# A change to a kernel

A Trainium2 kernel in Tile. Each change is traced through the code before it is run; then its result is given, and at the end why.

## The inputs

From the reference program:

~~~python
D_MODEL = 1024
BATCH = 1
SEQ = 512
DEPTH = 1
D_RNN = D_MODEL // 2
RNN_BLOCKS = 8
RNN_BLOCK = D_RNN // RNN_BLOCKS
CONV_WIDTH = 4
LRU_C = 8.0
N_HEADS = 8
HEAD_DIM = 64
N_KV = 2
REP = N_HEADS // N_KV
D_ATT = N_HEADS * HEAD_DIM
CMP_LEN = 32
CMP_STRIDE = 16
CMP_HIDDEN = 256
SLC_BLOCK = 64
SLC_TOPK = 16
WINDOW = 512
Q_BLOCK = 64
D_FF = 4 * D_MODEL
EPS = 1e-6
NEG = -1e30
FORCED = 1e4
kernel_name = 'hybrid_rglru_nsa_block'
_drawn_inputs = setup_inputs
def setup_inputs(seed: int = 0) -> dict:
    key = jax.random.key(seed)
    ks = jax.random.split(key, 32)
    L = DEPTH
    f32 = jnp.float32
    def nrm(k, shape, scale):
        return jax.random.normal(k, shape, f32) * scale
    def gain(k, n):
        return 1.0 + 0.05 * jax.random.normal(k, (L, n), f32)
    d_in = 2 * D_RNN + D_ATT + 6 * N_KV * HEAD_DIM + 3 * N_HEADS
    u = jax.random.uniform(ks[31], (L, D_RNN), f32, minval=0.9, maxval=0.999)
    a0 = u ** (1.0 / LRU_C)
    lam = jnp.log(a0) - jnp.log1p(-a0)
    return {
        'x': nrm(ks[0], (BATCH, SEQ, D_MODEL), 1.0),
        'c': nrm(ks[1], (BATCH, D_MODEL), 1.0),
        'ada_w': nrm(ks[2], (L, D_MODEL, 6 * D_MODEL), 0.1 * D_MODEL ** -0.5),
        'ada_b': nrm(ks[3], (L, 6 * D_MODEL), 0.01),
        'pre_norm_mix': gain(ks[4], D_MODEL),
        'w_in': nrm(ks[5], (L, D_MODEL, d_in), D_MODEL ** -0.5),
        'conv_w': nrm(ks[6], (L, CONV_WIDTH, D_RNN), CONV_WIDTH ** -0.5),
        'conv_b': nrm(ks[7], (L, D_RNN), 0.01),
        'lru_wa': nrm(ks[8], (L, RNN_BLOCKS, RNN_BLOCK, RNN_BLOCK), RNN_BLOCK ** -0.5),
        'lru_ba': nrm(ks[9], (L, D_RNN), 0.01),
        'lru_wx': nrm(ks[10], (L, RNN_BLOCKS, RNN_BLOCK, RNN_BLOCK), RNN_BLOCK ** -0.5),
        'lru_bx': nrm(ks[11], (L, D_RNN), 0.01),
        'lru_lambda': lam,
        'cmp_pos_k': nrm(ks[12], (L, CMP_LEN, HEAD_DIM), 0.1),
        'cmp_w1_k': nrm(ks[13], (L, CMP_LEN * HEAD_DIM, CMP_HIDDEN), (CMP_LEN * HEAD_DIM) ** -0.5),
        'cmp_w2_k': nrm(ks[14], (L, CMP_HIDDEN, HEAD_DIM), CMP_HIDDEN ** -0.5),
        'cmp_pos_v': nrm(ks[15], (L, CMP_LEN, HEAD_DIM), 0.1),
        'cmp_w1_v': nrm(ks[16], (L, CMP_LEN * HEAD_DIM, CMP_HIDDEN), (CMP_LEN * HEAD_DIM) ** -0.5),
        'cmp_w2_v': nrm(ks[17], (L, CMP_HIDDEN, HEAD_DIM), CMP_HIDDEN ** -0.5),
        'norm_rnn_out': gain(ks[18], D_RNN),
        'norm_att_out': gain(ks[19], D_ATT),
        'w_out': nrm(ks[20], (L, D_RNN + D_ATT, D_MODEL), (D_RNN + D_ATT) ** -0.5),
        'post_norm_mix': gain(ks[21], D_MODEL),
        'pre_norm_mlp': gain(ks[22], D_MODEL),
        'w_ff1': nrm(ks[23], (L, D_MODEL, D_FF), D_MODEL ** -0.5),
        'w_ff2': nrm(ks[24], (L, D_FF, D_MODEL), D_FF ** -0.5),
        'post_norm_mlp': gain(ks[25], D_MODEL),
    }
def setup_inputs(seed=0):
    import zlib
    import numpy as np
    out = dict(_drawn_inputs(seed))
    spreads = {}
    factors = {'lru_ba': 47.487, 'lru_bx': 31.379, 'cmp_pos_k': 8.0}
    for name, (base, spread) in spreads.items():
        noise = np.random.default_rng([zlib.crc32(name.encode()), seed]).standard_normal(out[name].shape)
        drawn = base * np.exp(spread * noise) if base else spread * noise
        out[name] = __import__('jax').numpy.asarray(drawn.astype(out[name].dtype))
    for name, factor in factors.items():
        out[name] = (out[name] * factor).astype(out[name].dtype)
    return out
~~~

## The kernel

This version passes the check below. Parts that the changes do not touch are left out, as marked.

~~~python
from contextlib import ExitStack
import concourse.bass as bass
import concourse.tile as tile
from concourse import mybir
F32 = mybir.dt.float32
F32R = mybir.dt.float32r
I32 = mybir.dt.int32
AF = mybir.ActivationFunctionType
ALU = mybir.AluOpType
PSUM = bass.MemoryType.PSUM
P = 128
S = 512
D = 1024
NT = 4
KD = 8
DFF = 4096
NF = DFF // P
NEG = -1e30
BIG = 3e38
# ... lines 20 to 26 stand in the diff
PART_BUFS = 4
SYNC = 0.17
TABLES = {AF.Exp: ("exp",), AF.Tanh: ("exp", "sigmoid", "gelu"), AF.Sigmoid: ("sigmoid",), AF.Sqrt: ("sqrt",),
          AF.Gelu_apprx_tanh: ("gelu",)}
DMA_LAT = 2.0
class Clocks:
# ... lines 33 to 39 left out
    def tile(self, pool, tag, bufs, shape, dtype, name):
        t = pool.tile(shape, dtype, tag=tag, bufs=bufs, name=name)
        key = t.tensor.name
        ring = self.slots.setdefault((id(pool), tag), [])
        if len(ring) < bufs:
            self.base[key] = 0.0
        else:
            old = ring.pop(0)
            self.base[key] = self.last(old)
            self.boxes.pop(old, None)
        ring.append(key)
        return t
# ... lines 52 to 69 left out
    def ready(self, *aps):
        r = 0.0
        for ap in aps:
            p0, p1, lo, hi = self.box(ap)
            for b in self.boxes.get(ap.tensor.name, ()):
                if b[0] < p1 and p0 < b[1] and b[2] < hi and lo < b[3]:
                    r = max(r, b[4])
        return r
    def issue(self, eng, cost, outs, ins):
# ... lines 79 to 95 left out
        done = end + (DMA_LAT if eng == "dma" else 0.0)
# ... lines 97 to 108 left out
    def mm(self, out, lhs, rhs, start, stop):
        n = out.free_size()
        fast = 1 if rhs.dtype == F32R and n >= 256 else 4
        self.issue("pe", n * fast / 2400 + 0.002, [out], [lhs, rhs])
        self.nc.tensor.matmul(out, lhs, rhs, start=start, stop=stop)
    def turn(self, out, src, ident):
        self.issue("pe", out.free_size() / 1175, [out], [src])
        self.nc.tensor.transpose(out, src, ident)
    def act(self, out, src, func, scale=1.0, bias=0.0, accum_out=None):
        ins = [src] + [a for a in (scale, bias) if not isinstance(a, float)]
        outs = [out] + ([accum_out] if accum_out is not None else [])
        cost = 0.05 + out.free_size() / 1200 + 0.043 * (src.space != PSUM) + 0.05 * (len(ins) + len(outs) - 2)
        if func in TABLES and self.table not in TABLES[func]:
            self.table = TABLES[func][0]
            self.free["act"] += 1.3
        self.issue("act", cost, outs, ins)
        kw = {} if accum_out is None else {"accum_out": accum_out}
        self.nc.scalar.activation(out, src, func, scale=scale, bias=bias, **kw)
# ... lines 127 to 144 left out
    def dve(self, what, out, *args, **kw):
        self.elem("dve", what, out, *args, **kw)
    def pool(self, what, out, *args, **kw):
        self.elem("pool", what, out, *args, **kw)
    def load(self, out, src):
        self.free["dge"] = max(self.free["dge"], 0.0) + 0.47
        self.free["dma"] = max(self.free["dma"], self.free["dge"])
        self.issue("dma", out.free_size() * out.shape[0] * 4 / 360000.0, [out], [src])
        self.nc.sync.dma_start(out, src)
class Stream:
    def __init__(self, gen):
        self.gen, self.want, self.done = gen, None, False
        self.advance()
    def ready(self):
        return float("inf") if self.done else self.want()
    def advance(self):
        try:
# ... lines 162 to 168 stand in the diff
        r = [s.ready() for s in lead]
        k = next((i for i, v in enumerate(r) if v <= now + 0.02), None)
        if k is None:
            k = min(range(len(r)), key=lambda i: r[i]) if r else None
# ... lines 173 to 183 stand in the diff
                    break
                s.advance()
class Weights:
    def __init__(self, clk, pool):
        self.clk, self.pool, self.jobs, self.index = clk, pool, [], {}
        self.loaded, self.parts, self.raw_live, self.part_live = {}, {}, [], []
        self.l = self.s = 0
        self.done = False
    def add(self, name, n, loads, split=True):
        self.index[name] = len(self.jobs)
        self.jobs.append((name, n, loads, split))
# ... lines 195 to 200 left out
    def ready(self):
        a = self.action()
        if a == "load":
            return 0.0
        if a is None:
            return float("inf")
        name, n, _, split = self.jobs[self.s]
        if not split:
            return 0.0
        c = self.clk
        return max(c.ready(self.loaded[name][:, :n]), c.slot(self.pool, "hi", PART_BUFS),
                   c.slot(self.pool, "lo", PART_BUFS), min(c.free["act"], c.free["dve"]))
    def load(self):
        name, _, loads, _ = self.jobs[self.l]
        raw = self.clk.tile(self.pool, "raw", RAW_BUFS, [P, 1024], F32, f"raw_{name}")
        for view, src in loads:
            self.clk.load(view(raw), src)
        self.loaded[name] = raw
        self.raw_live.append(name)
        self.l += 1
    def split(self):
        name, n, _, split = self.jobs[self.s]
        raw = self.loaded[name]
# ... lines 224 to 234 left out
    def advance(self):
        getattr(self, self.action())()
# ... lines 237 to 249 left out
def split_f32(c, hi, lo, src):
    n = hi.free_size()
    sb = src.space != PSUM
    if c.free["act"] + n / 1200 + 0.05 <= c.free["dve"] + n / (1900 if sb else 930) or not sb:
        c.act(hi, src, AF.Copy)
    else:
        c.dve("tensor_copy", hi, src)
    if sb and max(c.free["pool"], c.ready(hi)) + n / 450 < max(c.free["dve"], c.ready(hi)) + n / 930 + 0.1:
        c.pool("tensor_sub", lo, src, hi.bitcast(F32))
    else:
        c.dve("tensor_sub", lo, src, hi.bitcast(F32))
# ... lines 261 to 267 stand in the diff
    ctx = ExitStack()
    x, out = x[0], out[0]
    ada_w, w_in, w_out, w_ff1, w_ff2 = ada_w[0], w_in[0], w_out[0], w_ff1[0], w_ff2[0]
    count = [0]
    def nm(s):
        count[0] += 1
        return f"{s}_{count[0]}"
    const = ctx.enter_context(tc.tile_pool(name="const", bufs=1))
    wts = ctx.enter_context(tc.tile_pool(name="wts", bufs=1))
# ... lines 277 to 279 left out
    mp = mp_ctx.enter_context(tc.tile_pool(name="mp", bufs=1))
# ... lines 281 to 286 left out
    events = set()
    INF = float("inf")
    def bank(tag):
        return clk.tile(psum, tag, banks[tag], [P, 512], F32, nm(tag))
    def bank_free(tag):
        return clk.slot(psum, tag, banks[tag])
    def small(pl, tag, bufs, shape, dtype=F32):
# ... lines 294 to 299 stand in the diff
        v = t.rearrange("p a b -> p (a b)")[:, :2048].rearrange("p (a b) -> p a b", a=2)
        return [v[:, 0, :], v[:, 1, :]]
# ... lines 302 to 308 stand in the diff
        else:
            dve("tensor_copy", out, src)
    def tok(t):
        return slice(t * P, (t + 1) * P)
    def half(n):
        return slice(n * 512, n * 512 + 512)
# ... lines 315 to 321 stand in the diff
    load(vec1[V_PM:V_PM + 8, :], rows(pre_norm_mix))
    load(vec1[V_AB:V_AB + 48, :], rows(ada_b))
    xt = []
    for h in range(2):
        xt += halves(r8())
    ident = const.tile([P, P], F32, name="ident")
# ... lines 328 to 331 left out
    ones = const.tile([P, P], F32, name="ones")
# ... lines 333 to 349 left out
    cols = const.tile([P, 64], F32, name="cols")
    dve("tensor_copy", cols, pv1[:, :64])
    sil = const.tile([P, 8], F32, name="sil")
    cc = cols[:, V_C:V_C + 8]
    act(sil, cc, AF.Exp, scale=-1.0)
# ... lines 355 to 357 left out
    ab1 = const.tile([P, 48], F32, name="ab1")
# ... lines 359 to 370 left out
    V = [mp.tile([P, 4, 64], F32, name=f"V{t}") for t in range(NT)]
    VC = [mp.tile([32, 64], F32, name=f"VC{g}") for g in range(2)]
    attT = mp.tile([P, 4, 512], F32, name="attT")
    eg1 = [mp.tile([P, 3, 2, 4], F32, name=f"eg{t}") for t in range(NT)]
    hh = [hp.tile([P, 512], F32R, name=f"hh{k}") for k in range(KD)]
    hl = [hp.tile([P, 512], F32R, name=f"hl{k}") for k in range(KD)]
    W = Weights(clk, wts)
# ... lines 378 to 400 stand in the diff
        for n in range(2):
            for k2 in range(2):
                r0 = hf_ * 512 + k2 * 256
                W.add(f"o{hf_}{n}{k2}", 1024, [(lambda r: r.rearrange("p (k c) -> p k c", k=2),
                                               w_out[r0:r0 + 256, half(n)].rearrange("(k p) c -> p k c", p=P))])
    for f in range(NF):
        column_job(f"f{f}", w_ff1, f * P)
    for f in range(NF):
        W.add(f"d{f}", 1024, [(lambda r: r, w_ff2[tok(f), :])])
    def norm_x(t):
        ss = scol()
        act(ar_tile(), xt[t], AF.Square, accum_out=ss)
        rstd_of(ss, D)
        dve("tensor_scalar", xt[t], xt[t], ss, None, op0=ALU.mult)
    def ada_load(j, kh):
        w = p_tile()[:, :1024]
        wv = w.rearrange("p (k s q) -> p k s q", k=4, s=2)
        for s in range(2):
            src = ada_w[kh * 512:(kh + 1) * 512, s * D + j * P:s * D + (j + 1) * P]
            load(wv[:, :, s, :], src.rearrange("(k p) q -> p k q", p=P))
# ... lines 421 to 427 stand in the diff
                dve("tensor_scalar", acc, src, sil[:, 0:1], None, op0=ALU.mult)
            else:
                dve("scalar_tensor_tensor", acc, src, sil[:, k:k + 1], acc, op0=ALU.mult, op1=ALU.add)
        return acc
    accs = {}
    def prep_h(j, at):
        acc = accs.pop(j)
        pt = bank("tp")
        for t in range(NT):
            turn(pt[:, tok(t)], xt[t][:, tok(j)], ident)
        ps = bank("tp")
# ... lines 439 to 444 left out
        hf = pt_tile(F32)
        act(hh[j], pt, AF.Identity, bias=sa[:, 0:1], scale=sa[:, 1:2])
        act(hf, pt, AF.Identity, bias=sa[:, 0:1], scale=sa[:, 1:2])
# ... lines 448 to 452 left out
    wave = [bank("f"), bank("f"), bank("s"), bank("s"), bank("s"), bank("pv")]
    def first_wave():
        at = {0: [ada_load(0, 0)]}
# ... lines 456 to 459 left out
        at[1] = [ada_load(1, kh) for kh in range(2)]
# ... lines 461 to 469 left out
        at[2] = [ada_load(2, kh) for kh in range(2)]
        accs[1] = ada_chain(at[1], None, 0)
        prep_h(0, at)
        for j in range(KD):
# ... lines 474 to 478 left out
            if not last:
                if j + 2 < KD:
                    W.load()
                if j + 3 < KD:
                    at[j + 3] = [ada_load(j + 3, kh) for kh in range(2)]
                W.split()
                prep_h(j + 1, at)
                for n in range(6):
                    mm(wave[n], wgt[1][:, sl[n]], hh[j], False, False)
# ... lines 488 to 494 stand in the diff
            if j == 1:
                load(vec2[V_CB:V_CB + 4, :], rows(conv_b))
                load(vec2[V_BA:V_BA + 4, :], rows(lru_ba))
# ... lines 498 to 503 stand in the diff
            if j >= 5:
                while W.action() == "load" and W.l < KD + 3:
                    W.load()
                if j < 7:
                    W.split()
# ... lines 509 to 514 left out
    def q_evac(n, ps):
        for e in range(2):
            h = 2 * n + e
            act(Q[h][0:64, :], ps[64 * e:64 * e + 64, :], AF.Copy, scale=2.0 ** (h + 1) / 8.0)
        for e in range(2):
            h = 2 * n + e
            dve("scalar_tensor_tensor", Q[h][64:128, :], ps[64 * e:64 * e + 64, :], 2.0 ** (h + 1) / 8.0,
                Q[h][0:64, :].bitcast(F32), op0=ALU.mult, op1=ALU.subtract)
    def k_evac(ps, which):
        later = []
        for g in range(2):
# ... lines 526 to 530 left out
            k2 = K2[g][:, c0:c0 + 512].rearrange("p (a b) -> p a b", b=P)
# ... lines 532 to 534 left out
        for k2, src, k1 in later:
            for rs in (slice(0, 64), slice(64, 128)):
                dve("tensor_sub", k2[rs], src, k1[rs].bitcast(F32))
    kk = r8().rearrange("p a b -> p (a b)")[:, :2048].rearrange("p (v g t) -> p v g t", v=2, g=2)
    def kk_evac(v, on_dve):
        for g in range(2):
            for par in range(2):
                dst = kk[64 * par:64 * par + 64, v, g, 0:512 - par]
                src = wave[2 + v][64 * g:64 * g + 64, par:512]
                if on_dve:
# ... lines 545 to 551 stand in the diff
    cmt = mp.tile([P, 768], F32, name="cmt")
# ... lines 553 to 564 stand in the diff
                    src = kk[:, v, g, 16 * lh:16 * lh + 496].rearrange("p (c l two) -> p l c two", l=8,
                                                                      two=2)[:, :, :, 0]
                    p0 = V_PK + 16 * v + 8 * lh
                    pb = col2[:, p0:p0 + 8].unsqueeze(2).to_broadcast([P, 8, 31])
                    dve("tensor_add", blk[:, v, 8 * lh:8 * lh + 8, 32 * g:32 * g + 31], src, pb)
        events.add("blk")
# ... lines 571 to 579 stand in the diff
            yield lambda: max(W.when(name), clk.ready(hh[k], hl[k]), bank_free("f") if k == 0 else 0.0)
            if k == 0:
                w, ps = W.get(name), bank("f")
            mm3(ps, (w[0][:, tok(k)], w[1][:, tok(k)]), (hh[k], hl[k]), k == 0, k == KD - 1)
        W.drop(name)
# ... lines 585 to 591 stand in the diff
                    ps = bank(tag)[:, :280]
                wb = W.get(f"v{k // 3}")
                sl = slice((k % 3) * 280, (k % 3) * 280 + 280)
                mm(ps, hh[k][:, tok(t)], wb[0][:, sl], k == 0, False)
                mm(ps, hh[k][:, tok(t)], wb[1][:, sl], False, False)
                mm(ps, hl[k][:, tok(t)], wb[0][:, sl], False, k == KD - 1)
                if t == NT - 1 and k in (2, 5, 7):
                    W.drop(f"v{k // 3}")
            src = ps[:, :256].rearrange("p (a b) -> p a b", b=64)
            act(V[t], src, AF.Copy)
# ... lines 602 to 607 stand in the diff
            if l4 == 0:
                ph = bank("f")
            rv = W.get(f"c{v}{l4}").rearrange("p (l j) -> p l j", l=4)
            for l in range(4):
                ll = 4 * l4 + l
                mm(ph[:64, :256], blk[:, v, ll, :], rv[:, l, :], ll == 0, ll == 15)
            W.drop(f"c{v}{l4}")
# ... lines 615 to 617 left out
    def compress_out(hids):
# ... lines 619 to 632 left out
        pc2 = bank("tp")
        for g in range(2):
            for a in range(2):
                mm(pc2[:32, 64 * g:64 * g + 64], hidT[:, 1, a, 32 * g:32 * g + 32], w2t[:, 1, a, 0:64], a == 0, a == 1)
        for g in range(2):
            act(VC[g], pc2[:32, 64 * g:64 * g + 64], AF.Copy)
        events.add("vc")
# ... lines 640 to 684 stand in the diff
        yt = halves(r8()) + halves(r8())
        late["y"] = yt
        for n in range(2):
            for t in range(NT):
                for k in range(4):
                    nmw = f"o0{n}{k // 2}"
                    yield lambda: max(W.when(nmw), clk.ready(late["rh"][k], late["rl"][k]),
# ... lines 692 to 703 left out
        for t in range(NT):
            for n in range(2):
                for k in range(4):
# ... lines 707 to 712 left out
                    wk = [w[z][:, half(k % 2)] for z in range(2)]
                    mm3(ps, (Q[k][:, tok(t)], Q[4 + k][:, tok(t)]), wk, k == 0, k == 3)
                    if t == NT - 1 and k % 2:
                        W.drop(nmw)
                dve("scalar_tensor_tensor", yt[t][:, half(n)], ps, late["ra"][t], yt[t][:, half(n)],
                    op0=ALU.mult, op1=ALU.add)
            events.add(f"y{t}")
# ... lines 720 to 759 stand in the diff
            for e in range(2):
                load(wbt[64 * e:64 * e + 64, m, :, 64 * e:64 * e + 64],
                     w[0].rearrange("(c two) i j -> two i c j", two=2)[e])
        yield after("blk")
        lam = col2[:, V_LAM:V_LAM + 4]
        nl, e_, s_, s2, po, res = (sp[:, k, :] for k in range(6))
        dve("tensor_scalar", nl, lam, -1.0, None, op0=ALU.mult)
# ... lines 767 to 784 left out
        for ct in range(4):
            yield after(f"x{ct}", lambda: clk.ready(rnn["xpad"][:, ct, 3:515]))
            xpad = rnn["xpad"]
            if ct == 0:
                xc = rnn["xc"] = r8()
# ... lines 790 to 792 left out
            for j in range(3):
                yield lambda: 0.0
                k = V_CW + 4 * j + ct
                dve("scalar_tensor_tensor", o, xpad[:, ct, j:j + 512], col2[:, k:k + 1], o,
                    op0=ALU.mult, op1=ALU.add)
        events.add("xc")
        yield after("ri")
# ... lines 800 to 813 stand in the diff
            dve("scalar_tensor_tensor", o, rt[:, ct, :512], 1.0, tt[:, ct, :512], op0=ALU.add, op1=ALU.mult)
            yield lambda: 0.0
            dve("tensor_scalar", o, o, -1.0, 1.0, op0=ALU.mult, op1=ALU.add)
        yield lambda: clk.free["act"]
        for ct in range(4):
            act(tt[:, ct, :512], tt[:, ct, :512], AF.Sqrt)
        for ct in range(4):
# ... lines 821 to 823 left out
            pool("tensor_mul", o, o, it[:, ct, :512])
        for ct in range(4):
            yield lambda: clk.ready(tt[:, ct, :512])
            dve("tensor_tensor_scan", it[:, ct, :512], at[ct], tt[:, ct, :512], 0.0, op0=ALU.mult, op1=ALU.add)
        yield after("g", lambda: clk.free["act"])
        gt = rnn["g"]
        for ct in range(4):
# ... lines 831 to 846 stand in the diff
            for ct in range(4):
                mm(ps[:, t:t + 1], sq[ct][:, tok(t)], ones[:, 0:1], ct == 0, ct == 3)
        r = scol(4)
        dve("tensor_copy", r, ps[:, 0:4])
# ... lines 851 to 876 stand in the diff
            return [(384, 288)]
        if i == 1:
            return [(256, 288), (K_W, 256)]
# ... lines 880 to 885 left out
    def att_scores():
        for u, (g, i, pair) in enumerate(units):
            base = 128 * (3 - i)
            segs = ((K_C, K_W), (base, K_C), (K_W, K_W + P * (i + 1)))
            tiles = []
            for e in range(2):
                h = 4 * g + 2 * pair + e
# ... lines 893 to 899 stand in the diff
                    return max(clk.ready(Q[h], K1[g], K2[g]), clk.slot(psum, "s", 3, len(ch)), clk.slot(mp, "p", 4))
                yield can
                if e == 0:
                    mx = small(mp, "mx", 3, [P, 2, 4])
                    sm = small(mp, "sm", 3, [P, 3, 2])
                pt = p_tile()
                tiles.append(pt)
                seen = {}
                for c0, n in ch:
# ... lines 909 to 911 left out
                    for si, (a, b) in enumerate(segs):
# ... lines 913 to 915 left out
                        src, dst = ps[:, lo - c0:hi - c0], pt[:, lo - base:hi - base]
                        if si == 0:
                            bias = ctab[:, i, :]
                        else:
                            src = src.rearrange("p (a b) -> p a b", b=P)
                            dst = dst.rearrange("p (a b) -> p a b", b=P)
                            nb = (hi - lo) // P
                            k0 = 3 - i + (lo - K_W) // P
                            bias = tab[:, ::-1, :][:, 0:nb, :] if si == 1 else tab[:, k0:k0 + nb, :]
                        col = mx[:, e, si:si + 1] if hi == b else mx[:, e, 3:4]
# ... lines 926 to 941 left out
    def att_values():
        left = dict.fromkeys(range(NT), 4)
        for u, (g, i, pair) in enumerate(units):
# ... lines 945 to 950 left out
            turned = []
            pv = None
            todo = list(range(0, nb, 2))
            while todo or turned:
# ... lines 955 to 961 left out
                if todo and len(turned) < 2:
# ... lines 963 to 966 left out
                    tp = bank("tp")
# ... lines 968 to 974 left out
                else:
# ... lines 976 to 979 left out
                    for bi, (c0, w, v) in enumerate(sub):
                        o = bi * 256
                        mm(pv, v, ph[:w, o:o + 256], b0 + bi == 0, b0 + bi == nb - 1)
            ft = 2 * g + pair
            for e in range(2):
                act(attT[64 * e:64 * e + 64, ft, tok(i)], pv[:, e * P:(e + 1) * P], AF.Copy)
            events.add(f"u{u}")
            left[i] -= 1
            if left[i] == 0:
# ... lines 989 to 997 stand in the diff
        act(sq.rearrange("p (a b) -> p a b", b=P), attT[:, :, tok(t)], AF.Square)
        ps = bank("tp")
        for k in range(4):
            mm(ps[:, 0:1], sq[:, tok(k)], ones[:, 0:1], k == 0, k == 3)
        r = scol()
        dve("tensor_copy", r, ps[:, 0:1])
        rstd_of(r, 512)
        late.setdefault("ra", {})[t] = r
# ... lines 1006 to 1015 stand in the diff
    h2l = [fp.tile([P, 512], F32R, name=f"h2l_{k}") for k in range(KD)]
# ... lines 1017 to 1035 stand in the diff
        for th in range(2):
            ts2 = slice(th * 256, th * 256 + 256)
            for f in range(HALVES):
                for k in range(KD):
                    yield after(f"t{2 * th + 1}", lambda: max(
                        W.when(f"f{f}"), clk.ready(h2[k][:, ts2], h2l[k][:, ts2]),
                        bank_free("f" if f < 1 else "s") if (k, th) == (0, 0) else 0.0))
                    if (k, th) == (0, 0):
                        pss[f] = bank("pv" if f == 0 else "s")
                    w = W.get(f"f{f}")
                    mm3(pss[f][:, ts2], (w[0][:, tok(k)], w[1][:, tok(k)]), (h2[k][:, ts2], h2l[k][:, ts2]),
                        k == 0, k == KD - 1)
                if th == 1:
# ... lines 1049 to 1055 stand in the diff
    fT = [ff.tile([P, 512], F32, name=f"fT{f}") for f in range(NF)]
    def relu2(f, ps):
        act(fT[f], ps, AF.Relu)
        pool("tensor_mul", fT[f], fT[f], fT[f])
    def up():
        for f in range(HALVES):
            relu2(f, ffs["first"][f])
        for f in range(HALVES, NF):
            for k in range(KD):
                yield lambda: max(W.when(f"f{f}"), bank_free("f") if k == 0 else 0.0)
                if k == 0:
                    w, ps = W.get(f"f{f}"), bank("f")
                mm3(ps, (w[0][:, tok(k)], w[1][:, tok(k)]), (h2[k], h2l[k]), k == 0, k == KD - 1)
# ... lines 1069 to 1075 stand in the diff
            k = f - (NF - G_LAST)
            fh, fl = h2[k], h2l[k]
        else:
            fh = small(ff, "fh", 2, [P, 512], F32R)
            fl = small(ff, "fl", 2, [P, 512], F32R)
        act(fh, fT[f], AF.Copy)
# ... lines 1082 to 1100 left out
    def down_all():
# ... lines 1102 to 1116 left out
        for t in range(NT):
            for k in range(G_LAST):
                f = NF - G_LAST + k
                yield lambda: max(W.when(f"d{f}"), clk.ready(*last[k]))
# ... lines 1121 to 1127 stand in the diff
        'lru_bx', 'lru_lambda', 'cmp_pos_k', 'cmp_w1_k', 'cmp_w2_k', 'cmp_pos_v', 'cmp_w1_v', 'cmp_w2_v',
        'norm_rnn_out', 'norm_att_out', 'w_out', 'post_norm_mix', 'pre_norm_mlp', 'w_ff1', 'w_ff2',
        'post_norm_mlp']
def kernel(**inputs):
    import numpy as np
    import concourse.bacc as bacc
    from concourse.bass_utils import run_bass_kernel_spmd
    nc = bacc.Bacc("TRN2", target_bir_lowering=False, num_devices=1)
    arrays, args = {}, []
    for name in _INS:
        a = np.ascontiguousarray(inputs[name])
        arrays[f"in_{name}"] = a
        args.append(nc.dram_tensor(f"in_{name}", a.shape, mybir.dt.from_np(a.dtype), kind="ExternalInput").ap())
    args.append(nc.dram_tensor("out_0", (1, S, D), F32, kind="ExternalOutput").ap())
# ... lines 1142 to 1145 left out
~~~

## The check

Each version is built for the chip and then run in the instruction-level simulator with its race detector on. The run must end, and the outputs must be finite and agree with the reference within bounds. A version can fail by a data race, a semaphore race, a deadlock, NaN or inf, wrong values, a read of memory that it has not written, or a refusal by the build. The simulator fills memory that was never written with NaN and refuses most reads of bytes that still belong to an earlier tile. Tile gives a tile its slot at its first write; tiles of one tag take their slots in the order in which the code first writes them, while other ready work may be reordered; a deadlock over slots is found when the kernel is built.

## Change 1, to the kernel above

~~~diff
--- before.py
+++ after.py
@@ -20,7 +20,7 @@
 EPS = 1e-6
 C_G, C_X, C_Q, C_KC, C_VC, C_KS, C_VS, C_KW, C_VW = 0, 512, 1024, 1536, 1664, 1792, 1920, 2048, 2176
 V_C, V_PM, V_AB = 0, 8, 16
-V_NR, V_NA, V_CW, V_CB, V_BA, V_BX, V_LAM, V_PK, V_PV = 0, 4, 8, 24, 28, 32, 36, 40, 56
+V_NR, V_NA, V_CW, V_CB, V_BA, V_BX, V_LAM, V_PK, V_PV, V_P2 = 0, 4, 8, 24, 28, 32, 36, 40, 56, 72
 K_C, K_W, K_END = 512, 544, 1056
 G_LAST = 4
 RAW_BUFS = 3
@@ -162,7 +162,7 @@
             self.want = next(self.gen)
         except StopIteration:
             self.done = True
-def run_streams(clk, lead, back, until, slack=0.0):
+def run_streams(clk, lead, back, until):
     inf = float("inf")
     while not until():
         now = clk.free["pe"]
@@ -173,11 +173,11 @@
         if k is not None and r[k] < inf:
             lead[k].advance()
         else:
-            b = [s for s, _ in back if s.ready() < inf]
+            b = [s for s, _, _ in back if s.ready() < inf]
             if not b:
                 raise RuntimeError("stuck")
             min(b, key=lambda s: s.ready()).advance()
-        for s, eng in back:
+        for s, eng, slack in back:
             for _ in range(4):
                 v = max(s.ready(), clk.free[eng] if eng else 0.0)
                 if v > clk.free["pe"] + slack:
@@ -261,7 +261,7 @@
 def block_kernel(tc, x, c, ada_w, ada_b, pre_norm_mix, w_in, conv_w, conv_b, lru_wa, lru_ba, lru_wx,
                  lru_bx, lru_lambda, cmp_pos_k, cmp_w1_k, cmp_w2_k, cmp_pos_v, cmp_w1_v, cmp_w2_v,
                  norm_rnn_out, norm_att_out, w_out, post_norm_mix, pre_norm_mlp, w_ff1, w_ff2,
-                 post_norm_mlp, out, dbg=None):
+                 post_norm_mlp, out):
     nc = tc.nc
     clk = Clocks(nc)
     mm, turn, act, dve, pool, load = clk.mm, clk.turn, clk.act, clk.dve, clk.pool, clk.load
@@ -294,6 +294,8 @@
         return clk.tile(pl, tag, bufs, shape, dtype, nm(tag))
     def ar_tile():
         return small(wts, "ar", 2, [P, 1024])
+    def w8():
+        return small(mp, "w8", 1, [P, 2048])
     def r8():
         return small(rp, "r8", 4, [P, 4, 515])
     def halves(t):
@@ -302,7 +304,7 @@
     def p_tile():
         return small(mp, "p", 4, [P, K_END])
     def pt_tile(dt):
-        return small(mp, "pt", 6, [P, 512], dt)
+        return small(mp, "pt", 4, [P, 512], dt)
     def evac(out, src):
         if clk.free["act"] <= clk.free["dve"] + 0.1:
             act(out, src, AF.Copy)
@@ -315,7 +317,7 @@
     def after(ev, fn=None):
         return lambda: INF if ev not in events else (fn() if fn else 0.0)
     vec1 = const.tile([64, P], F32, name="vec1")
-    vec2 = const.tile([72, P], F32, name="vec2")
+    vec2 = const.tile([80, P], F32, name="vec2")
     def rows(v):
         return v.rearrange("o (a b) -> (o a) b", b=P)
     load(vec1[V_C:V_C + 8, :], rows(c))
@@ -378,23 +380,25 @@
     for j in range(KD):
         W.add(f"a{j}", 768, [(lambda r: r[:, 0:640], w_in[tok(j), C_Q + 256:C_VS]),
                              (lambda r: r[:, 640:768], w_in[tok(j), C_KW:C_VW])])
+    def column_job(name, w, col):
+        W.add(name, 1024, [(lambda r: r.rearrange("p (k c) -> p k c", k=8),
+                            w[:, col:col + P].rearrange("(k p) c -> p k c", p=P))])
+    for ct in range(2):
+        column_job(f"x{ct}", w_in, C_X + ct * P)
+    for v in range(2):
+        for l4 in range(4):
+            src = (cmp_w1_k, cmp_w1_v)[v][0][l4 * 512:(l4 + 1) * 512, :]
+            W.add(f"c{v}{l4}", 1024, [(lambda r: r.rearrange("p (l j) -> p l j", l=4),
+                                       src.rearrange("(l p) j -> p l j", p=P))], split=False)
+    for ct in range(2, 4):
+        column_job(f"x{ct}", w_in, C_X + ct * P)
     for b, nk in enumerate((3, 3, 2)):
         src = w_in[b * 384:b * 384 + nk * P, :].rearrange("(k p) c -> p k c", p=P)
         def vw(a, e, nk=nk):
             return lambda r: r[:, :nk * 280].rearrange("p (k c) -> p k c", k=nk)[:, :, a:e]
         W.add(f"v{b}", nk * 280, [(vw(0, 128), src[:, :, C_VS:C_KW]), (vw(128, 280), src[:, :, C_VW:C_VW + 152])])
-    for v in range(2):
-        for l4 in range(4):
-            src = (cmp_w1_k, cmp_w1_v)[v][0][l4 * 512:(l4 + 1) * 512, :]
-            W.add(f"c{v}{l4}", 1024, [(lambda r: r.rearrange("p (l j) -> p l j", l=4),
-                                       src.rearrange("(l p) j -> p l j", p=P))], split=False)
-    def column_job(name, w, col):
-        W.add(name, 1024, [(lambda r: r.rearrange("p (k c) -> p k c", k=8),
-                            w[:, col:col + P].rearrange("(k p) c -> p k c", p=P))])
     for n in range(2):
         column_job(f"q{n}", w_in, C_Q + n * P)
-    for ct in range(4):
-        column_job(f"x{ct}", w_in, C_X + ct * P)
     for ct in range(4):
         column_job(f"g{ct}", w_in, C_G + ct * P)
     for hf_ in range(2):
@@ -421,7 +425,7 @@
         return w.rearrange("p (k n) -> p k n", k=4)
     def ada_chain(tiles, acc, part):
         if acc is None:
-            acc = small(mp, "aacc", 2, [P, 256])
+            acc = small(wts, "aacc", 2, [P, 256])
         for k in range(4 * part, 4 * part + 4):
             src = tiles[k // 4][:, k % 4, :]
             if k == 0:
@@ -488,7 +492,7 @@
                 for n in range(6):
                     mm(wave[n], wgt[0][:, sl[n]], hl[j], False, False)
             else:
-                for n in (2, 3, 4, 5, 0, 1):
+                for n in range(6):
                     mm(wave[n], wgt[1][:, sl[n]], hh[j], False, False)
                     mm(wave[n], wgt[0][:, sl[n]], hl[j], False, True)
             W.drop(f"a{j}")
@@ -498,6 +502,7 @@
             if j == 2:
                 load(vec2[V_BX:V_BX + 4, :], rows(lru_bx))
                 load(vec2[V_LAM:V_LAM + 4, :], rows(lru_lambda))
+                load(vec2[V_P2:V_P2 + 8, :], rows(pre_norm_mlp))
             if j == 3:
                 for v0, pe_ in ((V_PK, cmp_pos_k), (V_PV, cmp_pos_v)):
                     load(vec2[v0:v0 + 16, :], pe_[0].rearrange("(l two) d -> l (two d)", two=2))
@@ -545,7 +550,7 @@
                     dve("tensor_copy", dst, src)
                 else:
                     act(dst, src, AF.Copy)
-    col2 = const.tile([P, 72], F32, name="col2")
+    col2 = const.tile([P, 80], F32, name="col2")
     blkt = r8()
     blk = blkt.rearrange("p a b -> p (a b)")[:, :2048].rearrange("p (v l c) -> p v l c", v=2, l=16)
     nc.gpsimd.memset(blkt.rearrange("p a b -> p (a b)")[:, :2048], 0.0)
@@ -553,12 +558,15 @@
     w2t = cmt[:, 0:512].rearrange("p (a b q) -> p a b q", a=2, b=2)
     hidT = cmt[:, 512:768].rearrange("p (a b q) -> p a b q", a=2, b=2)
     def after_wave():
+        q_evac(2, wave[0])
         kk_evac(0, False)
         kk_evac(1, True)
         yield lambda: 0.0
+        q_evac(3, wave[1])
         pv2 = bank("tp")
-        turn(pv2[:, :72], vec2, ident[:72, :72])
-        dve("tensor_copy", col2, pv2[:, :72])
+        turn(pv2[:, :80], vec2, ident[:80, :80])
+        dve("tensor_copy", col2, pv2[:, :80])
+        yield lambda: 0.0
         for v in range(2):
             for g in range(2):
                 for lh in range(2):
@@ -571,9 +579,6 @@
         yield lambda: 0.0
         k_evac(wave[4], "s")
         k_evac(wave[5], "w")
-        yield lambda: 0.0
-        q_evac(2, wave[0])
-        q_evac(3, wave[1])
         events.add("wave")
     def proj(name):
         for k in range(KD):
@@ -585,7 +590,7 @@
         return ps
     def values():
         for t in range(NT):
-            tag = "tp" if t < 2 else "f"
+            tag = "f"
             for k in range(KD):
                 yield lambda: max(W.when(f"v{k // 3}"), bank_free(tag) if k == 0 else 0.0)
                 if k == 0:
@@ -602,6 +607,7 @@
             e = eg1[t].rearrange("p b g r -> p (b g r)")
             act(e, ps[:, 256:280], AF.Exp, scale=-1.0)
             dve("tensor_scalar", e, e, 1.0, None, op0=ALU.add)
+            events.add(f"val{t}")
     def compress(v):
         for l4 in range(4):
             yield after("blk", lambda: max(W.when(f"c{v}{l4}"), bank_free("f") if l4 == 0 else 0.0))
@@ -640,45 +646,53 @@
     rnn = {}
     late = {}
     yp_ctx = ExitStack()
+    yp_ = []
+    def x_proj(ct):
+        ps = yield from proj(f"x{ct}")
+        act(rnn["xpad"][:, ct, 3:515], ps, AF.Copy)
+        events.add(f"x{ct}")
+    def gates():
+        yield after("xc", lambda: clk.ready(rnn["xc"]))
+        rnn["r"], rnn["i"] = r8(), r8()
+        for m, (dst, vb) in enumerate(((rnn["r"], V_BA), (rnn["i"], V_BX))):
+            for c4 in range(4):
+                yield lambda: bank_free("f")
+                ps = bank("f")
+                mm(ps, rnn["wbd"][:, m, c4, :], rnn["xc"][:, c4, :512], True, True)
+                act(dst[:, c4, :512], ps, AF.Sigmoid, bias=col2[:, vb + c4:vb + c4 + 1])
+        events.add("ri")
     def projections():
         for hf_ in range(2):
             load(w2t[:, 0, :, hf_ * 64:hf_ * 64 + 64], cmp_w2_k[0].rearrange("(a p) d -> p a d", p=P))
         load(w2t[:, 1, :, 0:64], cmp_w2_v[0].rearrange("(a p) d -> p a d", p=P))
-        yield from values()
+        rnn["xpad"] = r8()
+        nc.gpsimd.memset(rnn["xpad"][:, :, 0:3], 0.0)
+        yield from x_proj(0)
+        yield from x_proj(1)
         hids = []
         for v in range(2):
             hids.append((yield from compress(v)))
-        q_evac(0, (yield from proj("q0")))
-        events.add("q0")
+        yield from x_proj(2)
         yield from compress_out(hids)
-        q_evac(1, (yield from proj("q1")))
-        events.add("q1")
-        rnn["xpad"] = r8()
-        nc.gpsimd.memset(rnn["xpad"][:, :, 0:3], 0.0)
-        for ct in range(4):
-            ps = yield from proj(f"x{ct}")
-            act(rnn["xpad"][:, ct, 3:515], ps, AF.Copy)
-            events.add(f"x{ct}")
+        yield from x_proj(3)
+        yield from values()
+        yield from gates()
+        for n in range(2):
+            q_evac(n, (yield from proj(f"q{n}")))
+            events.add(f"q{n}")
         for ct in range(4):
             ps = yield from proj(f"g{ct}")
             if ct == 0:
+                yield after("ixc")
                 rnn["g"] = r8()
             act(rnn["g"][:, ct, :512], ps, AF.Copy)
-            if ct == 0:
-                yield after("xc", lambda: clk.ready(rnn["xc"]))
-                rnn["r"], rnn["i"] = r8(), r8()
-                for m, (dst, vb) in enumerate(((rnn["r"], V_BA), (rnn["i"], V_BX))):
-                    for c4 in range(4):
-                        ps = bank("f")
-                        mm(ps, rnn["wbd"][:, m, c4, :], rnn["xc"][:, c4, :512], True, True)
-                        act(dst[:, c4, :512], ps, AF.Sigmoid, bias=col2[:, vb + c4:vb + c4 + 1])
-                events.add("ri")
         events.add("g")
         hp_ctx.close()
         yp = yp_ctx.enter_context(tc.tile_pool(name="yp", bufs=1, side="right", reuse_waits="tile"))
+        yp_.append(yp)
         late["rh"] = [yp.tile([P, 512], F32R, name=f"rh{k}") for k in range(4)]
         late["rl"] = [yp.tile([P, 512], F32R, name=f"rl{k}") for k in range(4)]
-        for n in ("g1", "a2", "s2", "junk"):
+        for n in ("g1", "junk"):
             late[n] = yp.tile([P, D], F32, name=n + "row")
         events.add("yp")
         yield after("rh")
@@ -720,40 +734,59 @@
     def gain_split(src, gcol, hi, lo):
         act(hi, src, AF.Copy, scale=gcol)
         dve("scalar_tensor_tensor", lo, src, gcol, hi.bitcast(F32), op0=ALU.mult, op1=ALU.subtract)
-    def ada_row(part, dst, gain):
+    def ada_sum(part, n):
         tiles = []
         def fetch(k):
-            raw = ar_tile()
-            load(raw, ada_w[tok(k), part * D:(part + 1) * D])
+            raw = ar_tile().rearrange("p (k c) -> p k c", k=2)
+            load(raw, ada_w[k * 256:(k + 1) * 256, part * D + n * 512:part * D + n * 512 + 512]
+                 .rearrange("(k p) c -> p k c", p=P))
             tiles.append(raw)
         fetch(0)
+        acc = small(wts, "acc", 1, [P, 512])
         for k in range(KD):
-            if k + 1 < KD:
-                fetch(k + 1)
-            raw = tiles[k]
+            if k % 2 == 0 and k // 2 + 1 < KD // 2:
+                fetch(k // 2 + 1)
+            raw = tiles[k // 2][:, k % 2, :]
             yield lambda: clk.ready(raw)
             if k == 0:
-                dve("tensor_scalar", dst, raw, sil[:, 0:1], None, op0=ALU.mult)
+                dve("tensor_scalar", acc, raw, sil[:, 0:1], None, op0=ALU.mult)
             else:
-                dve("scalar_tensor_tensor", dst, raw, sil[:, k:k + 1], dst, op0=ALU.mult, op1=ALU.add)
-        brow = ar_tile()
-        load(brow[0:1, :], ada_b[0:1, part * D:(part + 1) * D])
-        if gain is not None:
-            grow = ar_tile()
-            load(grow, bass.AP(tensor=gain.tensor, offset=gain.offset, ap=[[0, P], [1, D]]))
+                dve("scalar_tensor_tensor", acc, raw, sil[:, k:k + 1], acc, op0=ALU.mult, op1=ALU.add)
+        return acc
+    def ada_row(part, dst, gain):
+        load(dst, bass.AP(tensor=gain.tensor, offset=gain.offset, ap=[[0, P], [1, D]]))
         for n in range(2):
-            yield lambda: max(clk.ready(dst, brow[0:1, :]), bank_free("tp"))
+            acc = yield from ada_sum(part, n)
+            brow = ar_tile()
+            load(brow[0:1, :512], ada_b[0:1, part * D + n * 512:part * D + n * 512 + 512])
+            yield lambda: max(clk.ready(acc, brow[0:1, :512]), bank_free("tp"))
             ps = bank("tp")
-            mm(ps, ones, dst[:, half(n)], True, False)
-            mm(ps, ones[0:1, :], brow[0:1, half(n)], False, True)
-            if gain is None:
-                act(dst[:, half(n)], ps, AF.Copy)
-            else:
-                dve("scalar_tensor_tensor", dst[:, half(n)], ps, 1.0, grow[:, half(n)], op0=ALU.add, op1=ALU.mult)
+            mm(ps, ones, acc, True, False)
+            mm(ps, ones[0:1, :], brow[0:1, :512], False, True)
+            dve("scalar_tensor_tensor", dst[:, half(n)], ps, 1.0, dst[:, half(n)], op0=ALU.add, op1=ALU.mult)
+    a2 = const.tile([P, 8], F32, name="a2")
+    s2 = const.tile([P, 8], F32, name="s2")
+    def ada_cols():
+        for part in (3, 4):
+            for n in range(2):
+                acc = yield from ada_sum(part, n)
+                yield lambda: max(clk.ready(acc), bank_free("tp"))
+                ps = bank("tp")
+                for j in range(4):
+                    mm(ps[:, j:j + 1], acc[:, tok(j)], ones[:, 0:1], True, True)
+                js = slice(4 * n, 4 * n + 4)
+                if part == 3:
+                    dve("tensor_add", s2[:, js], ps[:, 0:4], cols[:, V_AB + 24 + 4 * n:V_AB + 28 + 4 * n])
+                else:
+                    dve("tensor_add", a2[:, js], ps[:, 0:4], ab1[:, 32 + 4 * n:36 + 4 * n])
+                    dve("tensor_mul", a2[:, js], a2[:, js], col2[:, V_P2 + 4 * n:V_P2 + 4 * n + 4])
+        yield after("yp")
+        yield from ada_row(2, late["g1"], post_norm_mix)
+        events.add("g1")
     def vector_work():
         sp = const.tile([P, 6, 4], F32, name="sp")
         sp4 = const.tile([P, 2, 4], F32, name="sp4")
-        wbt = ar_tile().rearrange("p (m c j) -> p m c j", m=2, c=4)
+        wbt = w8()[:, :1024].rearrange("p (m c j) -> p m c j", m=2, c=4)
         rnn["wbd"] = wbt
         nc.gpsimd.memset(wbt, 0.0)
         for m, w in enumerate((lru_wa, lru_wx)):
@@ -800,14 +833,15 @@
         rt, it = rnn["r"], rnn["i"]
         for ct in range(4):
             pool("tensor_mul", it[:, ct, :512], it[:, ct, :512], xc[:, ct, :512])
+        events.add("ixc")
         tt = r8()
         for ct in range(4):
             act(tt[:, ct, :512], rt[:, ct, :512], AF.Tanh, scale=sp4[:, 0, ct:ct + 1])
         for ct in range(4):
             yield lambda: clk.free["act"]
             act(rt[:, ct, :512], rt[:, ct, :512], AF.Exp, scale=sp4[:, 1, ct:ct + 1])
-        at2 = [ar_tile(), ar_tile()]
-        at = [at2[ct // 2][:, half(ct % 2)] for ct in range(4)]
+        at = w8()
+        at = [at[:, half(ct)] for ct in range(4)]
         for ct in range(4):
             o = at[ct]
             yield lambda: clk.ready(rt[:, ct, :512], tt[:, ct, :512])
@@ -831,16 +865,13 @@
             act(gt[:, ct, :512], gt[:, ct, :512], AF.Gelu_apprx_tanh)
         for ct in range(4):
             pool("tensor_mul", it[:, ct, :512], it[:, ct, :512], gt[:, ct, :512])
-        if dbg:
-            for k in range(4):
-                load(dbg['rnnT'][k*P:(k+1)*P, :], it[:, k, :512])
         for ct in range(4):
             yield after("yp", lambda: clk.ready(it[:, ct, :512]))
             gain_split(it[:, ct, :512], col2[:, V_NR + ct:V_NR + ct + 1], late["rh"][ct], late["rl"][ct])
         yield lambda: bank_free("tp")
         ps = bank("tp")
-        sq2 = [ar_tile(), ar_tile()]
-        sq = [sq2[ct // 2][:, half(ct % 2)] for ct in range(4)]
+        sq = w8()
+        sq = [sq[:, half(ct)] for ct in range(4)]
         for ct in range(4):
             act(sq[ct], it[:, ct, :512], AF.Square)
         for t in range(NT):
@@ -851,26 +882,22 @@
         rstd_of(r, 512)
         rnn["rr"] = r
         events.add("rh")
-        yield from ada_row(2, late["g1"], post_norm_mix)
-        yield from ada_row(4, late["a2"], pre_norm_mlp)
-        yield from ada_row(3, late["s2"], None)
+    def residual():
         for t in range(NT):
             yield after(f"y{t}", lambda: clk.ready(late["y"][t]))
             y, x2 = late["y"][t], late["x2"][t]
             ss = scol()
             act(late["junk"], y, AF.Square, accum_out=ss)
             rstd_of(ss, D)
+            yield after("g1", lambda: clk.ready(late["g1"]))
             dve("tensor_mul", y, y, late["g1"])
             yield lambda: clk.ready(ss)
             dve("scalar_tensor_tensor", x2, y, ss, x2, op0=ALU.mult, op1=ALU.add)
             ss2 = scol()
-            if dbg:
-                load(dbg['x2'][tok(t), :], x2)
             act(late["junk"], x2, AF.Square, accum_out=ss2)
             rstd_of(ss2, D)
-            dve("tensor_mul", y, x2, late["a2"])
             yield lambda: clk.ready(ss2)
-            dve("scalar_tensor_tensor", y, y, ss2, late["s2"], op0=ALU.mult, op1=ALU.add)
+            dve("tensor_scalar", y, x2, ss2, None, op0=ALU.mult)
             events.add(f"h{t}")
     def seg_chunks(i):
         if i == 0:
@@ -893,7 +920,7 @@
                 slope = 2.0 ** -(h + 1)
                 ch = seg_chunks(i)
                 def can():
-                    if u >= 2 and f"u{u - 2}" not in events or "vc" not in events or "wave" not in events:
+                    if u >= 2 and f"u{u - 2}" not in events or not events >= {"vc", "wave", f"val{i}"}:
                         return INF
                     if g == 0 and f"q{pair}" not in events:
                         return INF
@@ -989,9 +1016,6 @@
                 yield lambda: max(clk.ready(attT[:, ft, tok(i)]), bank_free("tp"))
                 att_finish(i)
     def att_finish(t):
-        if dbg:
-            for k in range(4):
-                load(dbg['attT'][k*P:(k+1)*P, tok(t)], attT[:, k, tok(t)])
         for k in range(4):
             gain_split(attT[:, k, tok(t)], col2[:, V_NA + k:V_NA + k + 1], Q[k][:, tok(t)], Q[4 + k][:, tok(t)])
         sq = pt_tile(F32)
@@ -1006,10 +1030,11 @@
         events.add(f"att{t}")
     AW, PR, VW = Stream(after_wave()), Stream(projections()), Stream(vector_work())
     AS, AV = Stream(att_scores()), Stream(att_values())
+    AD, RS = Stream(ada_cols()), Stream(residual())
     while not AW.done:
         AW.advance()
-        PR.advance()
-    run_streams(clk, [AV, AS, PR], [(W, None), (VW, "dve")], lambda: AV.done and "rh" in events)
+    run_streams(clk, [AV, AS, PR], [(W, None, 4.0), (VW, "dve", 6.0), (RS, "dve", 6.0), (AD, "dve", 0.0)],
+                lambda: AV.done and "rh" in events)
     mp_ctx.close()
     fp = ctx.enter_context(tc.tile_pool(name="fp", bufs=1, reuse_waits="tile"))
     h2 = [fp.tile([P, 512], F32R, name=f"h2_{k}") for k in range(KD)]
@@ -1017,19 +1042,28 @@
     g2row = fp.tile([P, D], F32, name="g2row")
     ffs = {}
     def turn_h():
-        for t in range(NT):
-            for k4 in range(2):
-                yield after(f"h{t}", lambda: max(clk.ready(late["y"][t]), bank_free("tp")))
-                y = late["y"][t]
+        for th in range(2):
+            ts2 = slice(th * 256, th * 256 + 256)
+            for k2 in range(4):
+                yield lambda: INF if f"h{2 * th + 1}" not in events else max(
+                    clk.ready(*late["y"][2 * th:2 * th + 2]), bank_free("tp"))
                 tp = bank("tp")
-                for k in range(4):
-                    turn(tp[:, tok(k)], y[:, tok(4 * k4 + k)], ident)
-                for k in range(4):
-                    act(h2[4 * k4 + k][:, tok(t)], tp[:, tok(k)], AF.Copy)
-                for k in range(4):
-                    dve("tensor_sub", h2l[4 * k4 + k][:, tok(t)], tp[:, tok(k)], h2[4 * k4 + k][:, tok(t)].bitcast(F32))
-            events.add(f"t{t}")
-        events.add("turned")
+                for k in range(2):
+                    for e in range(2):
+                        turn(tp[:, tok(2 * k + e)], late["y"][2 * th + e][:, tok(2 * k2 + k)], ident)
+                for k in range(2):
+                    kk_ = 2 * k2 + k
+                    act(h2[kk_][:, ts2], tp[:, k * 256:k * 256 + 256], AF.Identity, scale=a2[:, kk_:kk_ + 1],
+                        bias=s2[:, kk_:kk_ + 1])
+                hf = small(yp_[0], "hf", 2, [P, 512], F32)
+                for k in range(2):
+                    kk_ = 2 * k2 + k
+                    dve("tensor_scalar", hf[:, k * 256:k * 256 + 256], tp[:, k * 256:k * 256 + 256],
+                        a2[:, kk_:kk_ + 1], s2[:, kk_:kk_ + 1], op0=ALU.mult, op1=ALU.add)
+                for k in range(2):
+                    kk_ = 2 * k2 + k
+                    dve("tensor_sub", h2l[kk_][:, ts2], hf[:, k * 256:k * 256 + 256], h2[kk_][:, ts2].bitcast(F32))
+            events.add(f"t{2 * th + 1}")
     HALVES = 4
     def up_first():
         pss = {}
@@ -1049,7 +1083,8 @@
                     W.drop(f"f{f}")
         ffs["first"] = pss
     TH, UF = Stream(turn_h()), Stream(up_first())
-    run_streams(clk, [TH, PR, UF], [(W, None), (VW, "dve")], lambda: TH.done and PR.done and UF.done and VW.done)
+    run_streams(clk, [TH, PR, UF], [(W, None, 4.0), (VW, "dve", 6.0), (RS, "dve", 6.0), (AD, "dve", 0.0)],
+                lambda: all(s.done for s in (TH, PR, UF, VW, RS, AD)))
     yp_ctx.close()
     qp_ctx.close()
     ff = ctx.enter_context(tc.tile_pool(name="ff", bufs=1, side="right", reuse_waits="tile"))
@@ -1069,7 +1104,7 @@
             W.drop(f"f{f}")
             relu2(f, ps)
     G2, UP = Stream(ada_row(5, g2row, post_norm_mlp)), Stream(up())
-    run_streams(clk, [UP], [(W, None), (G2, "dve")], lambda: UP.done and G2.done)
+    run_streams(clk, [UP], [(W, None, 4.0), (G2, "dve", 0.0)], lambda: UP.done and G2.done)
     ob = {}
     def split_f(f):
         if f >= NF - G_LAST:
@@ -1121,7 +1156,7 @@
                 down(f, t, W.get(f"d{f}"), last[k])
             finish(t)
     DN = Stream(down_all())
-    run_streams(clk, [DN], [(W, None)], lambda: DN.done)
+    run_streams(clk, [DN], [(W, None, 4.0)], lambda: DN.done)
     ctx.close()
     block_kernel.planned = dict(clk.free)
 _INS = ['x', 'c', 'ada_w', 'ada_b', 'pre_norm_mix', 'w_in', 'conv_w', 'conv_b', 'lru_wa', 'lru_ba', 'lru_wx',
~~~

### Trace

1. Hunks in order.
- Constants: `V_P2 = 72`.
- `run_streams`: slack per back stream; `dbg` goes.
- `w8` is new: tag "w8" in `mp`, one slot of [P, 2048]. "pt" goes from 6 slots to 4.
- `vec2` gets 80 rows.
- Weight jobs reordered: a, x0, x1, c, x2, x3, v, q, g, o, f, d.
- `aacc` moves to `wts`.
- Last wave trip uses `range(6)`.
- `pre_norm_mlp` is loaded to rows 72 to 79; `col2` is [P, 80].
- `after_wave` evacuates `wave[0]` and `wave[1]` early.
- `values` uses bank "f" only and adds `val{t}`.
- `projections` is reordered, with `x_proj` and `gates`; `xpad` is taken early; `g` waits for "ixc".
- `yp` loses two rows.
- `ada_sum`, `ada_row` and `ada_cols` use "ar" and one "acc" slot in `wts`; `a2` and `s2` are columns in `const`.
- `vector_work` uses `w8`; `residual` is its own stream; `can` tests `val{i}`; `turn_h` is rewritten with "hf" in `yp`; the stream lists change.

2. Columns. `vec2[V_P2:V_P2 + 8]` is filled at j == 2, and `turn(pv2[:, :80], vec2, ident[:80, :80])` is emitted after the wave. The widths 80, 80 and 80 agree. Readers of `col2` outside `after_wave` run after `while not AW.done`, or after event "blk", which follows the copy. The constructors of PR, VW and AD stop before any `col2` read. Closed.

3. Wave banks. The "f" banks were `wave[0]` and `wave[1]`. The first new bank("f") is taken in `proj("x0")`. Could it wait for a reader emitted later? `Stream(projections())` stops at the first yield of `proj`, before `bank("f")`. `PR.advance()` has left the AW loop, so `q_evac(3, wave[1])`, `kk_evac` and both `k_evac` calls are all emitted first. The "s" and "pv" banks are guarded by event "wave" in `can`. Closed.

4. Ring "r8", 4 slots, in code order of the first writes: xt pair 1, xt pair 2, blk, kk, xpad, xc, r, i, tt, g, then the y tiles and later ones.
- xpad needs xt pair 1, whose transposes are in the wave.
- xc needs xt pair 2, likewise.
- r and i need kk, last read by the `blk` additions, and blk, last read by `compress(1)`. Both are emitted before `gates`.
- tt needs xpad, whose convolution ends before "xc".
- g needs xc, last read by `pool("tensor_mul", it..., xc...)`. Would g be written before tt, and so swap slots? `events.add("ixc")`, `tt = r8()` and the Tanh calls have no yield between them, and g waits for "ixc". The order is r, i, tt, g.
- The y tiles come after "rh", when the squares of `it` have been emitted.
No cycle.

5. Events of PR and VW. PR emits x0 to x3, values, then waits for "xc"; VW needs only x0 to x3 for that. PR then adds "ri", VW adds "ixc", PR finishes g and adds "yp", and VW adds "rh". Each waits only for something the other already can do. `x_proj(2)` sits between `compress` and `compress_out` and takes an "f" bank. The earlier `proj("q0")` took one in the same place, so a `compress` result in PSUM is no new demand. Closed.

6. Weight order. Consumption is x0, x1, c00 to c13, x2, x3, v0 to v2, q0, q1, g0 to g3, equal to the job list. `values` keeps v0, v1 and v2 live until t = 3: three of four part slots, with x3 dropped before. The wave preloads up to `KD + 3`, that is x0, x1 and c00, three raw tiles. The body of `action` is left out; the order asks nothing new of it.

7. Tag "w8", one slot. `wbt` is written first and read by the eight gate matmuls, emitted before "ri". `at` is written after "ri" and read last by the scans. `sq` is written after those. `half(ct)` for ct = 3 ends at 2048, the tile's width. `wbt` takes columns 0 to 1023, 2·4·128. Closed.

8. Tag "pt", 4 slots. In `att_values`, `len(turned) < 2` allows two waiting tiles; `att_finish` adds one after its unit. `prep_h` shows one use. The demand of `compress` is left out, so that part stays open, though nothing printed reaches five.

9. `ada_sum`. Fetches happen before k = 0, at k = 0, 2 and 4. At k = 2 the third "ar" tile replaces tile 0, whose reads at k = 0 and 1 are already emitted. At k = 7 tile 3, second half, holds rows 896 to 1023, matching `sil[:, 7:8]`. Could another stream hold "ar"? VW no longer takes any, and G2 starts after AD is done. "acc" with one slot is rewritten only after the matmuls reading it were emitted. Closed on the printed lines.

10. `ada_cols`. `mm(ps[:, j:j + 1], acc[:, tok(j)], ones[:, 0:1], True, True)` gives 128 channel sums per column. Does the start flag of column 1 spoil column 0? The Trainium skill's PSUM page says the flag clears written bits and not data; each column is a complete single matmul, so column 0 keeps its value. Bias columns: 16 + 24 + 4n is part 3; `ab1[:, 32 + 4n]` is part 4, in a 48-wide tile. The writer of `ab1` is left out; its name and the earlier `1.0` addition agree. The result is (1 + scale)·gain in columns, the old formula.

11. `ada_row`. `dst` is loaded with the gain first, then each half becomes (ps + 1)·dst in place. The gain load precedes both halves, and AD waits for "yp" before touching `late["g1"]`. Bias half n uses `brow[0:1, :512]` from column n·512. Correct for parts 2 and 5.

12. `turn_h`. Columns 2k + e of the bank hold token tile 2·th + e of channel block 2·k2 + k, so `k * 256` onward is 256 tokens in order, matching `ts2`. Blocks 0 to 7 are all covered. `y` is now x2·rstd, and scale and shift arrive per partition. Are `a2` and `s2` written? `residual` needs "g1", which is added after both parts, and `turn_h` needs h1 or h3. The Vector operation has one PSUM tensor and two fp32 pointer scalars, and the next has two SBUF inputs starting at partition 0: legal. `h2l` subtracts the rounded high part from the fp32 value, so precision stays. Event names t1 and t3 match `up_first`.

13. Lifetimes. `mp_ctx.close()` follows "rh" and AV done; AD, RS and the rest of PR name only `wts`, `const`, `yp`, `rp`, Q and PSUM in printed lines. `yp` closes only after all six streams are done, so "hf" is safe. `yp` holds 16 + 8 + 4 = 28 KiB, against 32 before.

14. Space in the attention phase, bytes. `wts`: 12288 + 32768 + 8192 + 2048 + 2048 = 57344. `hp` 32768, `rp` about 32960, Q 16384. `mp` with p 16896, pt 8192, w8 8192, attT 8192, V 4096, VC 512, cmt 3072, eg 384, K tiles about 16896, small tiles about 200: 66632. `const` about 3040 on the printed lines. The sum is about 209100 against about 212,800, before the mask tables, whose lines are left out (a few KiB at most by their indexing). Growth is 6 KiB here and 4 KiB in the feed-forward phase. This is tight, and no printed line exceeds the limit.

15. Weighing. Slot orders, events, indices and operand rules all close. The riskiest new access is the write of `g` into the slot of `xc`, closed by `yield after("ixc")`. What remains is SBUF space and the unseen use of "pt" in `compress`. The forecast is a pass.

Verdict before the run: it passes the check (chance of passing: 79 in 100).

### Result

The version passed the check.

## Why change 1 passed

A near version read memory that it had not written, or went out of bounds:

~~~text
RuntimeError: Attempt to read data for sbuf tensor eg0_134 (id: 41) accessed memory that's uninitialized
~~~

From that version to this one:

~~~diff
--- before.py
+++ after.py
@@ -608,4 +608,5 @@
             act(e, ps[:, 256:280], AF.Exp, scale=-1.0)
             dve("tensor_scalar", e, e, 1.0, None, op0=ALU.add)
+            events.add(f"val{t}")
     def compress(v):
         for l4 in range(4):
@@ -920,5 +921,5 @@
                 ch = seg_chunks(i)
                 def can():
-                    if u >= 2 and f"u{u - 2}" not in events or "vc" not in events or "wave" not in events:
+                    if u >= 2 and f"u{u - 2}" not in events or not events >= {"vc", "wave", f"val{i}"}:
                         return INF
                     if g == 0 and f"q{pair}" not in events:
~~~

The new order breaks an old implied guarantee. Before the change `projections` ran `yield from values()` first, and "vc", added in `compress_out`, came later. So the old test in `can` for "vc" and "wave" also meant that `V[t]` and `eg1[t]` had been issued. Now `yield from compress_out(hids)` precedes `x_proj(3)` and `values()`, so "vc" says nothing about them. For g == 0 the test on `q{pair}` still covers this, since q0 and q1 follow `values()`. For g == 1 it does not: Q[4] to Q[7] come from `q_evac(2, wave[0])` and `q_evac(3, wave[1])` in `after_wave`.

The line that keeps it right is `not events >= {"vc", "wave", f"val{i}"}`, with `events.add(f"val{t}")` placed after the writes of `V[t]` and `eg1[t]`. A unit i can read only value blocks up to i, and `values` issues t in rising order, so `val{i}` covers them all.

The near version lacks just these two lines, and its run stopped at a read of "eg0_134", the tile eg1[0]. The reading line is left out; a g == 1 unit with i = 0 is the likely reader. Tile orders a read after a write only if the write was issued first, which the message bears out.

On a chip. No chip run of this version is shown, and a pass in the simulator leaves that open.

The trace in hindsight. The forecast was right, but the deciding risk was never traced. Step 1 lists "`can` tests `val{i}`" and no later step takes it up; step 5 follows PR and VW and leaves out the attention streams. Step 15 is false in "The riskiest new access is the write of `g` into the slot of `xc`": the near version's run shows that it was the attention read of `eg1`, issued ahead of `values`. Its "events ... all close" is also unsupported for `val{i}`. The recounted growth of 6 KiB and the 28 KiB for `yp` hold. The pass settles the doubts on SBUF space and on four "pt" slots for this build. Steps 6, 8, 10 and 14 rested partly on left-out lines.

To carry over. When a producer is moved behind an event that its consumers already wait for, list every tile that the event used to imply, and check that each consumer, above all one with its own bypass such as g == 1 here, waits for an event added after those writes.
